# A change to a kernel

A Trainium2 kernel in raw Bass. Each change is traced through the code before it is run; then its result is given, and at the end why.

## The inputs

From the reference program:

~~~python
D_MODEL = 1024
BATCH = 1
SEQ = 512
DEPTH = 2
DEC_BATCH = 8
DEC_SEQ = 8
PAST_LEN = 256
PAGE_SIZE = 128
N_MIXERS = 2
N_A_LAYERS = (DEPTH + 1) // 2
N_B_LAYERS = DEPTH // 2
A_HEADS = 8
A_KDIM = 128
A_VDIM = 256
A_QK_WIDTH = A_HEADS * A_KDIM
A_V_WIDTH = A_HEADS * A_VDIM
A_CHUNK = 32
B_GROUPS = ((128, 1), (512, 4), (2048, 16))
B_HEADS_PER_GROUP = 4
B_HEAD_DIM = 128
B_N_HEADS = len(B_GROUPS) * B_HEADS_PER_GROUP
B_WIDTH = B_N_HEADS * B_HEAD_DIM
B_QBLOCK = 128
ROPE_THETA = 10000.0
EPS = 1e-6
kernel_name = 'hgrn2_dilated_swa_adaln_decode_step'
_drawn_inputs = setup_inputs
def setup_inputs(seed: int = 0) -> dict:
    key = jax.random.key(seed)
    ks = jax.random.split(key, 24)
    nrm = jax.random.normal
    f32 = jnp.float32
    Hg, hd = B_HEADS_PER_GROUP, B_HEAD_DIM
    return {
        'x_prompt': nrm(ks[0], (BATCH, SEQ, D_MODEL), f32),
        'x_sample': nrm(ks[1], (DEC_BATCH, DEC_SEQ, D_MODEL), f32),
        'state_hgrn': 0.5 * nrm(ks[2], (N_A_LAYERS, DEC_BATCH, A_HEADS, A_KDIM, A_VDIM), f32),
        'cache_kv_w128': nrm(ks[3], (N_B_LAYERS, DEC_BATCH, min(128, PAST_LEN), 2, Hg, hd), f32),
        'cache_kv_w512': nrm(ks[4], (N_B_LAYERS, DEC_BATCH, min(512, PAST_LEN), 2, Hg, hd), f32),
        'cache_kv_w2048': nrm(ks[5], (N_B_LAYERS, DEC_BATCH, min(2048, PAST_LEN), 2, Hg, hd), f32),
        'c_prompt': nrm(ks[6], (BATCH, D_MODEL), f32),
        'c_sample': nrm(ks[7], (DEC_BATCH, D_MODEL), f32),
        'norm_w': 1.0 + 0.01 * nrm(ks[8], (DEPTH, D_MODEL), f32),
        'ada_w': 0.5 * D_MODEL ** -0.5 * nrm(ks[9], (DEPTH, D_MODEL, 3 * D_MODEL), f32),
        'ada_b': 0.01 * nrm(ks[10], (DEPTH, 3 * D_MODEL), f32),
        'a_lower_bounds': 0.1 * nrm(ks[11], (DEPTH, A_QK_WIDTH), f32),
        'a_w_in': D_MODEL ** -0.5 * nrm(ks[12], (N_A_LAYERS, D_MODEL, 2 * A_QK_WIDTH + 2 * A_V_WIDTH), f32),
        'a_b_f': 0.1 * nrm(ks[13], (N_A_LAYERS, A_QK_WIDTH), f32),
        'a_g_norm_w': 1.0 + 0.01 * nrm(ks[14], (N_A_LAYERS, A_VDIM), f32),
        'a_w_out': A_V_WIDTH ** -0.5 * nrm(ks[15], (N_A_LAYERS, A_V_WIDTH, D_MODEL), f32),
        'b_w_in': D_MODEL ** -0.5 * nrm(ks[16], (N_B_LAYERS, D_MODEL, 4 * B_WIDTH), f32),
        'b_q_norm_w': 1.0 + 0.01 * nrm(ks[17], (N_B_LAYERS, B_HEAD_DIM), f32),
        'b_k_norm_w': 1.0 + 0.01 * nrm(ks[18], (N_B_LAYERS, B_HEAD_DIM), f32),
        'b_w_out': B_WIDTH ** -0.5 * nrm(ks[19], (N_B_LAYERS, B_WIDTH, D_MODEL), f32),
    }
def setup_inputs(seed=0):
    import zlib
    import numpy as np
    out = dict(_drawn_inputs(seed))
    spreads = {}
    factors = {'cache_kv_w128': 5.913,
     'cache_kv_w512': 8.0,
     'cache_kv_w2048': 8.0,
     'norm_w': 5.781,
     'a_g_norm_w': 8.0,
     'b_q_norm_w': 8.0,
     'b_k_norm_w': 8.0,
     'a_b_f': 3.167}
    for name, (base, spread) in spreads.items():
        noise = np.random.default_rng([zlib.crc32(name.encode()), seed]).standard_normal(out[name].shape)
        drawn = base * np.exp(spread * noise) if base else spread * noise
        out[name] = __import__('jax').numpy.asarray(drawn.astype(out[name].dtype))
    for name, factor in factors.items():
        out[name] = (out[name] * factor).astype(out[name].dtype)
    return out
~~~

## The kernel

This version passes the check below. Parts that the changes do not touch are left out, as marked.

~~~python
from contextlib import ExitStack
import numpy as np
import concourse.bass as bass
from concourse import mybir
F32 = mybir.dt.float32
F32R = mybir.dt.float32r
U8 = mybir.dt.uint8
ALU = mybir.AluOpType
ACT = mybir.ActivationFunctionType
AX_X = mybir.AxisListType.X
P = 128
D = 1024
KD = D // P
TP = 512
DB, DS = 8, 8
TS = DB * DS
T = TP + TS
HT = T // 2
HP = TP // 2
HS = HP + TS
NC_ = DB + 1
# ... lines 22 to 25 left out
CH = TP // P
LEVELS = (1, 2, 4, 8, 16, 32, 64)
MASKED = 5
BL = 32
NB = CH + 1
XS = 8
BH, BHD = 12, 128
BW = BH * BHD
GH = 4
# ... lines 35 to 40 left out
KVS = 5
TICKETS = 6
def perm(ap):
    return ap.rearrange("p (i q r) -> p r q i", q=4, r=4)
def quarters(ap):
    return ap.rearrange("p (r q i) -> p r q i", r=4, q=4)
# ... lines 47 to 95 left out
        self.eng, self.sem, self.n = eng, sem, 0
# ... lines 97 to 100 left out
def program(nc, I, O):
    with ExitStack() as ctx:
        def sb(name, shape, dt=F32, stack=ctx):
            return stack.enter_context(nc.sbuf_tensor(name, shape, dt))
        def sem(name):
            return ctx.enter_context(nc.semaphore(name))
# ... lines 107 to 113 left out
        oz_low = sb("oz_low", [P, 2 * AH, T], F32R, stack=in_place)
        in_place.close()
        oz = sb("oz", [P, 2 * AH, T])
        ident = sb("ident", [P, P])
        ones = sb("ones", [P, P])
        eps = sb("eps", [P, 1])
        ada = sb("ada", [P, 2, 3 * KD, NC_])
# ... lines 121 to 131 left out
        PJ = ctx.enter_context(nc.psum_tensor("PJ", [P, 4, 512], F32))
        X = ctx.enter_context(nc.psum_tensor("X", [P, 4, 512], F32))
# ... lines 134 to 141 left out
        raw_split = sem("raw_split")
        raw_used = sem("raw_used")
        hi_done = sem("hi_done")
        pj_ready = sem("pj_ready")
        pj_read = [sem("pj_read0"), sem("pj_read1")]
# ... lines 147 to 182 left out
        parked1, unparked1, y_t, y_read = (sem(x) for x in "parked1 unparked1 y_t y_read".split())
        y_out = [sem("y_out0"), sem("y_out1")]
# ... lines 185 to 207 left out
        split_no = {}
# ... lines 209 to 251 left out
        OUT1 = ATT0 + 12 * GH
# ... lines 253 to 271 left out
        def parts_of(key):
            i = split_no[key][0] % SPLITS
            nk, width = stream[index[key]][2:4]
            return [w[:, i, 0:nk * width].rearrange("p (k c) -> p k c", k=nk) for w in (w_hi, w_lo)]
# ... lines 276 to 299 left out
        def begin(t):
            if t >= 2:
                wait_read(nc.tensor, t - 2)
            return t % 2
# ... lines 304 to 307 left out
        def project_T(t, key, ks=range(KD), cut=HT):
            nc.tensor.wait_ge(raw_split, split_no[key][0] + 1)
            s = begin(t) if 0 in ks else t % 2
            wh, wl = parts_of(key)
# ... lines 312 to 319 left out
        def row_passes(tile, k, wh, wl):
            rows = slice(tile * P, tile * P + P)
# ... lines 322 to 427 left out
        def norm_square(eng, xT, sq, k):
            if k >= 2:
                eng.wait_ge(sq_sum, 3 + k - 1)
            slot = min(k, 1)
            pairs = ((quarters(sq[:, slot, 0:TP]), perm(xT[:, k, 0:TP])), (sq[:, slot, TP:T], xT[:, k, TP:T]))
            for out, x in pairs:
                if eng is nc.scalar:
                    ins = eng.activation(out, x, ACT.Square)
                else:
                    ins = eng.tensor_tensor(out, x, x, ALU.mult)
# ... lines 438 to 463 left out
        def amplify(m):
            dve = nc.vector
            seqs = lambda ap: ap.rearrange("p (b t) -> p b t", b=DB)
# ... lines 467 to 470 left out
        def second_norm_dve(dve, chain):
# ... lines 472 to 497 left out
            for low_seqs in (h_lo[:, :, TP:T], h_hi[:, :, T:T + TS]):
                ins = dve.tensor_tensor(low_seqs, xa[:, :, TP:T], h_hi[:, :, TP:T].bitcast(F32), ALU.subtract)
# ... lines 500 to 502 left out
        def first_norm_pe(n):
# ... lines 504 to 508 left out
            slot = (0, 2, 0, 2, 3)[n]
# ... lines 510 to 512 left out
        def first_pe(pe):
            pe.wait_ge(s_x[0], 32)
            for k in range(KD):
# ... lines 516 to 519 left out
                rows, seqs = x_turned(k)
# ... lines 521 to 554 left out
        def first_tickets(pe, k):
            pe.wait_ge(n_hx, k + 1)
            pe.wait_ge(n_lo, k + 1)
            for t in range(2):
                pe.wait_ge(raw_split, t + 1)
                wh, wl = parts_of(("w", 0, t))
# ... lines 561 to 593 left out
        def first_dve(dve, chain):
# ... lines 595 to 612 left out
            for k in range(KD):
                dve.wait_ge(x_t, k + 1)
                rows, seqs = x_turned(k)
# ... lines 616 to 714 left out
        def pool_scan(pool, h):
# ... lines 716 to 718 left out
            seqs = lambda ap: ap[:, TP:T].rearrange("p (n t) -> p n t", t=DS)
            nc.gpsimd.tensor_tensor(qz[:, b, :, 0:DS], seqs(qe[:, b]), seqs(q_[:, b]), ALU.mult).then_inc(qe_done, 1)
            nc.gpsimd.tensor_tensor(qe[:, b, 0:TP], qe[:, b, 0:TP], q_[:, b, 0:TP], ALU.mult).then_inc(qe_done, 1)
        def dve_level(dve, h, i):
# ... lines 723 to 730 left out
            else:
                if h >= 1:
                    dve.wait_ge(kt_ready, h)
                seqs = lambda ap: ap[:, TP:T].unsqueeze(1).to_broadcast([P, 2, TS])
# ... lines 735 to 737 left out
        def act_step(act, chain, h):
# ... lines 739 to 745 left out
            def z_sigmoid(h, j):
                act.wait_ge(pj_ready, ticket_w(h, 4 + j) + 1)
# ... lines 748 to 753 left out
            if new:
# ... lines 755 to 757 left out
                act.wait_ge(pj_ready, ticket_w(h, 0) + 1)
# ... lines 759 to 774 left out
            if h == AH:
# ... lines 776 to 778 left out
                for i in (6, 7):
                    for s0_, s1_, t0_, t1_ in level_blocks(i):
                        ins = act.activation(at[s0_:s1_, :, t0_:t1_], wide_at(i)[s0_:s1_], ACT.Copy)
                ins.then_inc(at_done, 1)
            if h > AH:
                oz_hi(14, 16)
            if new:
                act.wait_ge(pj_ready, ticket_w(h, 1) + 1)
                if h >= 1:
                    act.wait_ge(b_done, h)
                act.activation(halves(fg[:]), pj(1), ACT.Sigmoid, bias=bf[:, h:h + 1]).then_inc(pj_read[1], 1)
# ... lines 790 to 796 left out
                act.wait_ge(pj_ready, ticket_w(h, 2) + 1)
                act.activation(v_[:, b, 0:CH, :].rearrange("p c v -> p (c v)"),
                               PJ[:, 0:2, :].rearrange("p e n -> p (e n)"), ACT.Copy).then_inc(pj_read[0], 1)
            if scan:
                act.wait_ge(kt_ready, g + 1)
                act.activation(kr[:].rearrange("p c k -> p (c k)"), X[:, 3, :], ACT.Copy).then_inc(kr_done, 1)
                if new:
                    level_exps(4, 5)
                if h == AH:
                    act.wait_ge(up_ready, g + 1)
                    act.wait_ge(sp_out, 16 * g)
                    act.activation(sc[:, 0], X[:, 0, 0:ADV], ACT.Copy).then_inc(at_done, 1)
                act.wait_ge(orow_ready, g + 1)
                act.activation(orow[:], X[:, 2, 0:ADV], ACT.Copy).then_inc(orow_done, 1)
# ... lines 811 to 813 left out
                act.activation(os_[:], X[:, 2, 384:512].rearrange("p (j t) -> p j t", j=2), ACT.Copy).then_inc(os_done, 1)
            if new:
                level_exps(5 if scan else 6, XS)
            if new:
                act.wait_ge(pj_ready, ticket_w(h, 3) + 1)
# ... lines 819 to 821 left out
                if h < AH - 1:
                    act.wait_ge(raw_used, 4 + 4 * h)
                    act.activation(adr[:], PJ[:, 3, :], ACT.Copy).then_inc(adr_done, 1)
# ... lines 825 to 833 left out
            if h == AH:
                act.wait_ge(gram_read, 3 * g + 2)
                for q in range(4):
                    r = slice(BL * q, BL * q + BL)
                    ins = act.activation(at[r, :, r], atd[r, 0:CH], ACT.Copy)
                ins.then_inc(at_done, 1)
                oz_hi(12, 14)
            if scan:
                act.wait_ge(up_read, g + 1)
                act.dma_start(O["hgrn_prompt"][0, 0, g], sc[:, CH - 1, :]).then_inc(sp_out, 16)
                act.wait_ge(ub_read, g + 1)
                act.dma_start(O["hgrn_sample"][0, :, g].rearrange("b k v -> k b v"), s0[:, g % 2]).then_inc(s0_out[g % 2], 16)
# ... lines 846 to 852 left out
        def dve_gram(dve, chain, g, group):
# ... lines 854 to 856 left out
            if group < 2:
                for i in range(max(3 * group, 1), 3 * group + 3):
                    n = NB if i <= 3 else CH
                    ins = dve.copy_predicated(atd[:, 0:n], lev[:, i - 1, :].unsqueeze(1).to_broadcast([P, n, BL]),
# ... lines 861 to 863 left out
            else:
# ... lines 865 to 870 left out
                for x in range(2):
                    r = slice(BL * x, BL * x + BL)
                    ins = dve.tensor_copy(atz[r, x], atd[r, CH])
                for i in (6, 7) if g < AH - 1 else ():
                    for s0_, s1_, t0_, t1_ in level_blocks(i):
                        ins = dve.tensor_copy(at[s0_:s1_, :, t0_:t1_], wide_at(i)[s0_:s1_])
            ins.then_inc(gram_read, 1)
            dve.wait_ge(gram_read, 3 * g + group + 1)
        def dve_sub(dve, h, i):
# ... lines 880 to 889 left out
            else:
                for ap, o, n in ((b_[:, 0:TP], d[:, 0:TP], P), (b_[:, TP:T], d[:, TP:T], DS)):
                    bb, oo = (y.rearrange("p (c t) -> p c t", t=n) for y in (ap, o))
                    ins = dve.tensor_tensor(oo, bb[:, :, n - 1:n].to_broadcast([P, bb.shape[1], n]), bb, ALU.subtract)
                ins.then_inc(sub_done, 1)
        def dve_step(dve, chain, h):
# ... lines 896 to 903 left out
            def z_gate(h, j):
                dve.wait_ge(z_sig, 2 * h + j + 1)
                dve.tensor_tensor(halves(oz[:, 2 * h + j, :]), pj(j), halves(oz[:, 2 * h + j, :]),
                                  ALU.mult).then_inc(pj_read[j], 1)
            if new:
                dve.wait_ge(q_sig, h + 1)
                dve.tensor_tensor(halves(q_[:, b]), pj(0), halves(q_[:, b]), ALU.mult).then_inc(pj_read[0], 1)
# ... lines 911 to 928 left out
            if new:
# ... lines 930 to 934 left out
                dve.tensor_scalar(k_[:, b], fg[:], -1.0, 1.0, ALU.mult, ALU.add).then_inc(k_done, 1)
# ... lines 936 to 940 left out
            def masked_keys():
# ... lines 942 to 944 left out
                dve.tensor_tensor(kz[:], X[:, bank, c0:c0 + P].unsqueeze(1).to_broadcast(kz_in),
                                  seqm[:].unsqueeze(2).to_broadcast(kz_in), ALU.mult).then_inc(kz_done, 1)
            gram()
            if new:
                dve.wait_ge(g_done, h + 1)
                dve.tensor_tensor_scan(b_[:], reset[:], fg[:], 0.0, ALU.mult, ALU.add).then_inc(b_done, 1)
                dve.wait_ge(b_done, h + 1)
                for i in range(8):
# ... lines 953 to 959 left out
                    if i == 1:
                        dve.wait_ge(eb_done, h + 1)
                        dve.tensor_copy(dl[:, b, 0:CH], qe[:, b, P - 1:TP:P])
                        dve.tensor_copy(dl[:, b, CH:], qe[:, b, TP + DS - 1:T:DS]).then_inc(dl_done, 1)
# ... lines 964 to 970 left out
            if scan:
# ... lines 972 to 978 left out
                for c in range(1, CH):
                    ins = dve.scalar_tensor_tensor(out=sc[:, c], in0=sc[:, c - 1], scalar=dl[:, gb, c:c + 1],
# ... lines 981 to 984 left out
                ins.then_inc(up_read, 1)
# ... lines 986 to 995 left out
            def new_states(banks, done):
                dve.wait_ge(ua_ready, g + 1)
                for r in banks:
                    for m in range(2):
                        n = r % 2 * 4 + r // 2 * 2 + m
                        ins = dve.scalar_tensor_tensor(out=s0[:, gb, n], in0=s0[:, gb, n],
# ... lines 1002 to 1004 left out
                ins.then_inc(done, 1)
# ... lines 1006 to 1015 left out
        def dve_residual(dve, chain, layer, t, m, xT, yg):
            s = t % 2
            dve.wait_ge(pj_ready, t + 1)
            gate = ada[:, layer, 2 * KD + m, 0:1]
            y, ys, x = PJ[:, 2 * s:2 * s + 2, 0:HP], PJ[:, 2 * s + 1, HP:HS], xT[:, m, 0:TP]
            pairs = [(y, halves(x))]
            if layer:
                y = y.rearrange("p e (r q i) -> p e r q i", r=2, q=4)
                pairs = [(y[:, r // 2, r % 2], perm(x)[:, r]) for r in range(4)]
            for y, x in pairs:
                dve.scalar_tensor_tensor(out=x, in0=y, scalar=gate, in1=x, op0=ALU.mult, op1=ALU.add)
            seqs = lambda ap: ap.rearrange("p (b t) -> p b t", b=DB)
            chain(dve.tensor_tensor(seqs(yg[:, s]), seqs(ys),
                                    ada[:, layer, 2 * KD + m, 1:].unsqueeze(2).to_broadcast([P, DB, DS]), ALU.mult))
            dve.tensor_tensor(xT[:, m, TP:T], xT[:, m, TP:T], yg[:, s], ALU.add).then_inc(pj_read[s], 1)
# ... lines 1031 to 1068 left out
        def pe_turn_seq_keys(pe, g):
# ... lines 1070 to 1074 left out
            pe.transpose(X[:, bank, c0:c0 + P], kh[:, TP:T + TS], ident[:]).then_inc(kt_ready, 1)
# ... lines 1076 to 1111 left out
        def pe_new_states(pe, g):
            for m in range(2):
                for r in range(4):
                    rows = slice(32 * r, 32 * r + 32)
# ... lines 1116 to 1221 left out
        def pe_out(pe, name, m, blocks):
            layer, nk = (0, 8) if name == "out0" else (1, 6)
            t = (OUT0, OUT1)[layer] + m
            for n in blocks:
                if n % nk == 0:
                    pe.wait_ge(raw_split, split_no[(name, m, n // nk)][0] + 1)
                if n == 0:
                    begin(t)
                if m == 0:
                    pe.wait_ge(ol_done, 2 * AH * layer + n + 1)
                wh, wl = parts_of((name, m, n // nk))
                blk = n if layer == 0 else n % 3 * GH + n // 3
                lo = oz_low[:, blk, :]
                for i, (a, b) in enumerate(((wh, o_hi(n)), (wh, lo), (wl, o_hi(n)))):
                    for e, (x, z) in enumerate(((0, HP), (HP, T))):
                        last = pe.matmul(PJ[:, 2 * (t % 2) + e, 0:z - x], a[:, n % nk, :], b[:, x:z],
# ... lines 1238 to 1240 left out
            if blocks and blocks[-1] == 2 * nk - 1:
                last.then_inc(pj_ready, 1)
        def o_hi(n):
            return h_flat[n // 8][:, n % 8 * T:(n % 8 + 1) * T]
        def oz_hi(n0, n1):
            act = nc.scalar
            act.wait_ge(pj_ready, OUT0)
            for n in range(n0, n1):
                act.wait_ge(fin_done, n + 1)
                act.activation(o_hi(n), oz[:, n, :], ACT.Copy).then_inc(oh_done, 1)
        def oz_lo(n0, n1):
            for n in range(n0, n1):
                nc.vector.wait_ge(oh_done, n + 1)
                nc.vector.tensor_tensor(oz_low[:, n, :], oz[:, n, :], o_hi(n).bitcast(F32),
# ... lines 1255 to 1264 left out
        tail = oz[:].rearrange("p a b -> p (a b)")[:, BH * T:]
        tail_at = [0]
        def in_tail(*shape):
# ... lines 1268 to 1270 left out
            assert tail_at[0] <= (2 * AH - BH) * T
# ... lines 1272 to 1279 left out
        rows = sb("rows", [P, 2, CH + 1, 2, BHD], stack=st2)
# ... lines 1281 to 1287 left out
        kvc = sb("kvc", [P, KVS, DB, BHD], stack=st2)
        kcT = sb("kcT", [P, DB, P], stack=st2)
        pz = sb("pz", [P, 4, DB, 32], stack=st2)
# ... lines 1291 to 1295 left out
        qs = in_tail(DB, 32)
# ... lines 1297 to 1325 left out
        masks_raw = p0_all
        n0, n12 = 2 * P, 2 * P
        masks = ((m0, masks_raw[:, 0:n0], I["c_mask0"]),
                 (m12[:].rearrange("p g k -> p (g k)"), masks_raw[:, n0:n0 + n12], I["c_mask12"]),
                 (ms_, masks_raw[:, n0 + n12:n0 + n12 + MS], I["c_masks"]))
        xpark1 = nc.dram_tensor("xpark1", (P, KD * T), F32, kind="Internal").ap()
        st3 = ExitStack()
# ... lines 1333 to 1338 stand in the diff
        TILE_AT = (0, TP - 320, TP - 192, TP)
        SEG = (0, 192, 512, MS)
        GROUP_OF = (0, 1, 1, 2)
        kv_total, kv_count = [], [0] * KVS
        def kv_tile(j, i):
            return (8 * j + i) % KVS
        def kv_load(sp, j, i):
# ... lines 1346 to 1352 left out
            slot = m % KVS
            src = I[CACHES[n]][0, :, :, side, j, :].rearrange("b k c -> k b c")
            if n == 3:
                parts = [(kvc[16 * x:16 * x + 16, slot], src[x:PAST:16]) for x in range(DS)]
            else:
                k0 = P * (n == 2)
                parts = [(kvc[:, slot], src[k0:k0 + P])]
            for dst, ap in parts:
                sp.dma_start(dst, ap).then_inc(kv_in[slot], 16)
        def kv_value(j, i):
            m = 8 * j + i
            return 16 * sum(DS if x % 4 == 3 else 1 for x in range(m % KVS, m + 1, KVS))
        def store_rows(sp, side, g, j, tiles, done):
            name = ("kv128", "kv512", "kv2048")[g]
            out = O[name + "_prompt"][0, 0, :, side, j, :]
# ... lines 1368 to 1371 left out
            out = O[name + "_sample"][0, :, :, side, j, :].rearrange("b t c -> (b t) c")
            sp.dma_start(out, tiles[0:TS, CH, :]).then_inc(done, 16)
        def store_k(sp, j, g):
            w = 3 * j + g
            sp.wait_ge(rows_done, 3 * w + 3)
            store_rows(sp, 0, g, j, rows[:, w % 2, :, 1, :], k_out[w % 2])
        def store_v(sp, j):
            sp.wait_ge(v0_done, j + 1)
            sp.wait_ge(pj_read[1], (ticket_a(j, 7)) // 2 + 1)
            sp.dma_start(O["kv128_prompt"][0, 0, :, 1, j, :], vr[:, 0, CH - 1, :]).then_inc(v_out, 16)
            sp.dma_start(O["kv128_sample"][0, :, :, 1, j, :].rearrange("b t c -> (b t) c"), vr[0:TS, 0, CH, :]).then_inc(v_out, 16)
            for g in (1, 2):
                store_rows(sp, 1, g, j, vr[:, g], v_out)
        after = {}
        def at_piece(key, ahead, what, *args):
            after.setdefault(index[key] + ahead, []).append((what, args))
        for j in range(GH):
# ... lines 1389 to 1394 left out
            for i in range(5, 8):
                at_piece(("a", j, 11), min(i - 2, 5) if j < GH - 1 else 3, kv_load, j, i)
            if j < GH - 1:
# ... lines 1398 to 1401 left out
        def chunk_in(j, g, c):
# ... lines 1403 to 1405 left out
            elif j == 0 and g == 0:
                out = PJ[:, 2 * c:2 * c + 2, 0:256]
            else:
                out = PJ[:, bank, :].rearrange("p (t f) -> p t f", t=2)
            return out.rearrange("p t (s c) -> p t s c", s=2)
        def seq_rows(j, g):
            return X[:, 2, 0:256] if j == 0 and g == 0 else PJ[:, 2, 0:256]
        def rope_act(act, chain, j, g, c):
# ... lines 1414 to 1417 left out
            else:
                act.wait_ge(pj_ready, ticket_a(j, 2 * g + c // 2) + 1)
# ... lines 1420 to 1428 left out
            for x in range(2 * n):
                ins = act.activation(sq_[0:p, x * BHD:(x + 1) * BHD],
                                     chunk_in(j, g, c)[:, x // 2, x % 2, :], ACT.Square,
                                     accum_out=ssum[0:p, u % 2, x:x + 1])
            chain(ins)
# ... lines 1434 to 1436 left out
        def rope_dve(dve, chain, j, g, c):
# ... lines 1438 to 1445 left out
            done = (a_xn, pj_read[0], seq_xn)[c]
            dve.tensor_tensor(xn, chunk_in(j, g, c), rr[0:p, u % 2, 0:2 * n].rearrange("p (t s) -> p t s", t=n)
                              .unsqueeze(3).to_broadcast([p, n, 2, BHD]), ALU.mult).then_inc(done, 1)
# ... lines 1449 to 1452 left out
            dst = rows[0:p, w % 2, t0:t0 + n]
            dve.tensor_tensor(dst, xn, tcos[0:p, t0:t0 + n], ALU.mult).then_inc(a_cos, 1)
            dve.wait_ge(a_cos, u + 1)
        def wait_xn(eng, j, g, c):
            if c == 1:
                wait_read(eng, ticket_a(j, 2 * g))
            else:
                eng.wait_ge(a_xn if c == 0 else seq_xn, 3 * j + g + 1)
        def rope_pool(pool, j, g, c):
# ... lines 1462 to 1475 left out
            nc.gpsimd.tensor_tensor(out, out, ra[0:p, 0:n * 256], ALU.add).then_inc(rows_done, 1)
        def rows_k(pe, j, t, tile, kk, first):
            key = ("a", j, t + kk)
            pe.wait_ge(raw_split, split_no[key][0] + 1)
# ... lines 1480 to 1495 left out
        def pe_first_rows(pe):
# ... lines 1497 to 1508 left out
            for k in range(KD):
                if k == 3:
                    turn_late_ada(pe)
                if k % 4 == 0:
                    pe.wait_ge(raw_split, split_no[("a", 0, k // 4)][0] + 1)
# ... lines 1514 to 1525 left out
            last.then_inc(pj_ready, 1)
# ... lines 1527 to 1532 left out
            last.then_inc(pj_ready, 1)
        def pe_rows_23s(pe, j, t):
# ... lines 1535 to 1541 left out
            for tile in (3, 4):
                rows_k(pe, j, t, tile, 1, False).then_inc(pj_ready, 1)
        def pe_v0_rows(pe, j):
# ... lines 1545 to 1548 left out
            pe.transpose(X[:, 1, 0:P], vt0[:, TP:TP + P], ident[:]).then_inc(v0_t, 1)
# ... lines 1550 to 1783 left out
        def act_attention(act, chain, j):
            a, old = j - 1, j > 0
            def qkt(g):
# ... lines 1787 to 1795 left out
                act.activation(qkT[:, g, :, TP:T], X[:, 2, 0:2 * P].rearrange("p (s t) -> p s t", s=2)[:, :, 0:TS],
                               ACT.Copy).then_inc(qkt_read, 1)
            def rows_out(a):
                act.wait_ge(vc_used, a + 1)
                act.activation(prow.rearrange("p g c -> p (g c)"), X[:, 2, 0:3 * P], ACT.Copy).then_inc(prow_done, 1)
            def pt_out(a, i):
# ... lines 1802 to 1805 left out
                act.activation(pt_flat[:, x0:x0 + (2 * TP if i else 7 * P)],
                               X[:, 0:2, :].rearrange("p e n -> p (e n)")[:, 0:(2 * TP if i else 7 * P)],
                               ACT.Copy).then_inc(pt_read, 1)
            def kt(n):
# ... lines 1810 to 1812 left out
                act.activation(kcT[:].rearrange("p (e b) k -> p e (b k)", e=2), X[:, 0:2, :], ACT.Copy).then_inc(kc_read, 1)
            def exps(g):
                act.wait_ge(s_max, 3 * j + g + 1)
                for r in range(CH):
# ... lines 1817 to 1820 left out
                    ins = act.activation(x, x, ACT.Exp, scale=SCALE, bias=low, accum_out=total)
                ins.then_inc(s_exp, 1)
# ... lines 1823 to 1827 left out
            def z_sigmoid(k):
                act.wait_ge(pj_ready, ticket_a(j, k) + 1)
                act.activation(halves(oz[:, (k - 9) * GH + j, :]), pj(k), ACT.Sigmoid).then_inc(za_sig, 1)
            def vt0_out():
                act.wait_ge(pj_ready, ticket_a(j, 8) + 1)
# ... lines 1833 to 1837 left out
                act.activation(vt0[:, TP:T], PJ[:, 1, HP:HS], ACT.Copy).then_inc(pj_read[0], 1)
            def v0_out():
                act.wait_ge(v0_t, j + 1)
                act.activation(vr[:, 0, 0:CH, :], X[:, 0, :].rearrange("p (t c) -> p t c", c=P), ACT.Copy)
                act.activation(vr[0:TS, 0, CH, :], X[0:TS, 1, 0:P], ACT.Copy).then_inc(v0_done, 1)
# ... lines 1843 to 1848 left out
            def pts_out(a):
# ... lines 1850 to 1852 left out
                act.activation(pts[0:TS], X[0:TS, 2, 4 * TS:7 * TS].rearrange("p (n t) -> p n t", n=3),
                               ACT.Copy).then_inc(pts_read, 1)
            def o1_hi(n0, n1):
                for n in range(n0, n1):
                    act.wait_ge(pj_ready, OUT1)
                    act.wait_ge(o_read, n + 1)
                    act.wait_ge(os1_read, n // 3 + 1)
                    act.activation(o_hi(n), oz[:, n % 3 * GH + n // 3, :], ACT.Copy).then_inc(oh_done, 1)
            for k in range(12 if j < GH - 1 else 8):
# ... lines 1862 to 1865 left out
                elif 7 <= k <= 8:
                    if k == 7:
# ... lines 1868 to 1871 left out
                        act.wait_ge(pj_ready, ticket_a(j, 6) + 1)
                        for g in range(2):
                            ins = act.activation(vr[:, 1 + g, 0:CH, :], PJ[:, 0:2, :].rearrange(
                                "p e (t g c) -> p g (e t) c", g=2, c=P)[:, g], ACT.Copy)
                        ins.then_inc(pj_read[0], 1)
                        act.wait_ge(pj_ready, ticket_a(j, 7) + 1)
# ... lines 1878 to 1947 left out
        def dve_attention(dve, chain, j):
            a, old = j - 1, j > 0
            def mask(g):
# ... lines 1951 to 1954 left out
                if g == 0:
                    for t0, t1, c0 in ((0, 1, P), (1, CH, 0)):
                        ins = dve.scalar_tensor_tensor(
# ... lines 1958 to 1960 left out
                else:
                    x = p12[:, g - 1]
                    parts = ((nm[:, g], x),)
                    ins = dve.scalar_tensor_tensor(
                        out=x, in0=m12[:, g - 1, :].unsqueeze(1).to_broadcast([P, CH, P]), scalar=NEG,
                        in1=X[:, 1 + g, :].rearrange("p (r k) -> p r k", k=P), op0=ALU.mult, op1=ALU.add)
                ins.then_inc(s_mask, 1)
                dve.wait_ge(s_mask, 3 * j + g + 1)
                for low, x in parts:
                    ins = dve.tensor_reduce(out=low, in_=x, axis=AX_X, op=ALU.max, negate=True)
# ... lines 1971 to 1973 left out
            def mask_s(jj, g):
# ... lines 1975 to 1980 left out
                dve.scalar_tensor_tensor(out=x, in0=ms_[:, c0:c1], scalar=NEG, in1=s_rows(g),
                                         op0=ALU.mult, op1=ALU.add).then_inc(ss_mask, 1)
# ... lines 1983 to 1985 left out
            def weigh(n, nmx, w, low, n_max, maxes, done):
# ... lines 1987 to 1989 left out
                dve.tensor_tensor(w, low.unsqueeze(1).to_broadcast([n, 3, low.shape[1]]), nmx, ALU.subtract).then_inc(done, 1)
# ... lines 1991 to 2002 left out
            def z_gate(k):
                dve.wait_ge(za_sig, 3 * j + k - 8)
                z = halves(oz[:, (k - 9) * GH + j, :])
                dve.tensor_tensor(z, pj(k), z, ALU.mult).then_inc(pj_read[k % 2], 1)
                wait_read(dve, ticket_a(j, k))
            def scale_p():
# ... lines 2009 to 2011 left out
                dve.tensor_tensor(swap_z[:, 0:4 * CH].rearrange("p (t r) -> p t r", t=CH), of_t.unsqueeze(2).to_broadcast([P, CH, 4]),
                                  cx[:, 0].unsqueeze(1).to_broadcast([P, CH, 4]), ALU.mult).then_inc(swap_in, 1)
                dve.tensor_tensor(p12[:], p12[:], cx[:, 1:3].unsqueeze(3).to_broadcast([P, 2, CH, P]),
                                  ALU.mult).then_inc(p_scaled, 1)
            def stats_in():
# ... lines 2017 to 2020 left out
                dve.tensor_tensor(swap_z[:].rearrange("p (r x) -> p r x", r=4),
                                  nat.rearrange("p s t -> p (s t)").unsqueeze(1).to_broadcast(shape),
                                  of_r.unsqueeze(2).to_broadcast(shape), ALU.mult).then_inc(swap_in, 1)
            def stats_out():
# ... lines 2025 to 2027 left out
                dve.tensor_tensor(picked, X[:, 2, 384:384 + 8 * CH].rearrange("p (x t) -> p x t", t=CH),
                                  of_t.unsqueeze(1).to_broadcast(shape), ALU.mult).then_inc(swap_read, 1)
# ... lines 2030 to 2032 left out
            def scale_p0(a):
# ... lines 2034 to 2036 left out
                dve.tensor_tensor(picked, X[:, 0, 384:384 + 4 * CH].rearrange("p (t r) -> p t r", t=CH),
                                  of_r.unsqueeze(1).to_broadcast(shape), ALU.mult).then_inc(swap_read, 1)
                dve.wait_ge(swap_read, 2 * a + 2)
                chain(dve.tensor_reduce(out=cx0, in_=picked, axis=AX_X, op=ALU.add))
                for t0, t1, c0 in ((0, 1, P), (1, CH, 0)):
                    x = p0[:, t0:t1, c0:]
                    ins = dve.tensor_tensor(x, x, cx0[:, t0:t1].unsqueeze(2).to_broadcast([P, t1 - t0, 2 * P - c0]), ALU.mult)
                ins.then_inc(p_scaled, 1)
# ... lines 2045 to 2047 left out
            def seq_scale(a):
# ... lines 2049 to 2051 left out
                for g in range(3):
                    x = ps_[:, SEG[g]:SEG[g + 1]]
                    ins = dve.tensor_scalar(x, x, cxs[:, g:g + 1], None, ALU.mult)
                ins.then_inc(ps_scaled, 1)
            def gate_seqs(a):
                dve.wait_ge(os_turned, a + 1)
                z = oz[:, a:BH:GH, TP:T]
                dve.tensor_tensor(z, z, X[:, 2, 0:3 * TS].rearrange("p (g t) -> p g t", g=3),
                                  ALU.mult).then_inc(os1_read, 1)
            def o1_lo(n0, n1):
                for n in range(n0, n1):
                    dve.wait_ge(oh_done, 2 * AH + n + 1)
                    blk = n % 3 * GH + n // 3
                    dve.tensor_tensor(oz_low[:, blk, :], oz[:, blk, :], o_hi(n).bitcast(F32),
                                      ALU.subtract).then_inc(ol_done, 1)
            for k in range(12 if j < GH - 1 else 8):
# ... lines 2068 to 2077 left out
                elif k == 7:
                    add_halves(AH + 4 * j + 3, PJ[:, 2, 0:256], seq_sum, vr[0:TS, 1:3, CH, :])
# ... lines 2080 to 2116 left out
            if j == GH - 1:
# ... lines 2118 to 2124 left out
                split_lo(("out1", 0, 0))
# ... lines 2126 to 2129 left out
                split_lo(("out1", 0, 1))
# ... lines 2131 to 2136 left out
                split_lo(("out1", 1, 0))
# ... lines 2138 to 2144 left out
                o1_lo(6, BH)
        def attention_tables(dve, chain):
# ... lines 2147 to 2149 left out
            for s in range(2):
                for x in range(2):
                    w, w2 = (qkw[:, s, y * h:(y + 1) * h].unsqueeze(1).to_broadcast([P, CH + 1, h]) for y in (x, 1 - x))
# ... lines 2153 to 2165 left out
        def pe_y(pe, m):
            wait_read(pe, OUT1 + m)
            if m >= 2:
                pe.wait_ge(y_read, m - 1)
            bank = 2 * (m % 2)
            for t in range(CH):
                pe.transpose(X[:, bank, t * P:(t + 1) * P], xT2[:, m, t * P:(t + 1) * P], ident[:])
            pe.transpose(X[:, bank + 1, 0:P], xT2[:, m, T - P:T], ident[:]).then_inc(y_t, 1)
        def act_y(act, m):
            act.wait_ge(y_t, m + 1)
            bank = 2 * (m % 2)
            if m >= 2:
                act.wait_ge(y_out[m % 2], 32 * (m // 2))
            act.activation(yr[:, m % 2, 0:CH, :], X[:, bank, :].rearrange("p (t f) -> p t f", t=CH), ACT.Copy)
            act.activation(yr[TS:P, m % 2, CH, :], X[TS:P, bank + 1, 0:P], ACT.Copy).then_inc(y_read, 1)
        def store_y(act, m):
            act.wait_ge(y_read, m + 1)
            f = slice(m * P, (m + 1) * P)
            act.dma_start(O["y_prompt"][0, :, f].rearrange("(t p) f -> p t f", p=P),
# ... lines 2185 to 2190 stand in the diff
            x_tiles = I["x_prompt"][0].rearrange("(t p) f -> p t f", p=P)
            sp.dma_start(ident[:], I["c_ident"]).then_inc(s_ident, 16)
            sp.dma_start(x_row[:, 0:CH, 0:D // 2], x_tiles[:, :, 0:D // 2]).then_inc(s_x[0], 16)
            sp.dma_start(x_row[0:TS, CH, :], I["x_sample"].rearrange("b t f -> (b t) f")).then_inc(s_x[0], 16)
            sp.dma_start(x_row[:, 0:CH, D // 2:D], x_tiles[:, :, D // 2:D]).then_inc(s_x[1], 16)
            def first_ada_in(c):
                for q in range(4):
                    sp.dma_start(pre[:, 4 * c + q, :].rearrange("p (k c) -> p k c", k=2),
                                 cols(adaw[0], 2 * q, 2, c * 512, 512)).then_inc(pre_in[c], 16)
            first_ada_in(0)
            for n, (key, src, nk, width, freed) in enumerate(stream):
# ... lines 2202 to 2244 left out
                    wait_read(sp, OUT0 + 7)
                    sp.dma_start(xpark1, xT1[:].rearrange("p k t -> p (k t)")).then_inc(parked1, 16)
                for what, args in after.get(n, ()):
                    what(sp, *args)
                if key == ("out1", 1, 1):
                    sp.wait_ge(os1_read, GH)
                    sp.wait_ge(k_out[0], 80 * 6)
# ... lines 2252 to 2259 stand in the diff
            nc.gpsimd.memset(eps[:], EPS).then_inc(ones_done, 1)
            nc.gpsimd.memset(scT[:], 0.0).then_inc(ones_done, 1)
            for n in range(3):
                s = n % 2 * 2
                pool.wait_ge(n_sq, 2 * n + 2)
                nc.gpsimd.tensor_tensor(nsq[:, s], nsq[:, s], nsq[:, s + 1], ALU.add).then_inc(sq_sum, 1)
            pool.wait_ge(n_ms, 5)
# ... lines 2267 to 2269 left out
            nc.gpsimd.tensor_tensor(twice[:], ident[:, 0:TS], ident[:, TS:P], ALU.add).then_inc(ones_done, 1)
            for h in range(AH + 1):
                if h < AH:
                    pool_scan(pool, h)
                if 1 <= h <= AH - 2:
                    pool.wait_ge(sq_done, h)
                    nc.gpsimd.tensor_tensor(sq0[:, 0], sq0[:, 0], sq0[:, 1], ALU.add).then_inc(sum_done, 1)
# ... lines 2277 to 2284 left out
            for j in range(GH):
# ... lines 2286 to 2288 left out
                for g in range(3):
# ... lines 2290 to 2292 left out
                    nc.gpsimd.tensor_copy(qs[:, :, 0:DS], qkT[:, g, 0, TP:T].rearrange("p (b t) -> p b t", b=DB)).then_inc(qs_done, 1)
        @block.scalar
        def _(act):
# ... lines 2296 to 2316 left out
                split_hi(("a", 0, kk))
            second_norm_act(act, chain)
            act.wait_ge(parked1, 16)
            for j in range(GH):
                act_attention(act, chain, j)
            for m in range(KD):
                split_out(split_hi, "out1", m)
# ... lines 2324 to 2331 stand in the diff
            dve.wait_ge(c_sig, 1)
            dve.tensor_tensor(c_sg[:], c_sg[:], c_row[:], ALU.mult).then_inc(c_silu, 1)
            dve.wait_ge(c_t, 1)
            dve.wait_ge(ones_done, 3)
            dve.tensor_copy(scT[:, :, 0:NC_], X[:, 3, 0:KD * NC_].rearrange("p (k n) -> p k n", k=KD)).then_inc(c_sb, 1)
            first_dve(dve, chain)
            split_lo(("w", 0, 2))
# ... lines 2339 to 2348 left out
            for m in range(KD):
# ... lines 2350 to 2360 left out
                dve_residual(dve, chain, 0, OUT0 + m, m, xT1, yg)
# ... lines 2362 to 2367 left out
                    add_square(nsq1, m)
            second_norm_dve(dve, chain)
            dve.wait_ge(tab_done, 1)
            dve.wait_ge(parked1, 16)
            dve.memset(rows[TS:P, :, CH], 0.0)
            for j in range(GH):
                dve_attention(dve, chain, j)
# ... lines 2375 to 2381 stand in the diff
            for _ in range(WARM):
                pe.matmul(X[:, 0, 0:P], ones[:], ones[:], start=True, stop=True)
            pe.wait_ge(c_silu, 1)
            pe.wait_ge(s_ident, 16)
            for k in range(KD):
                last = pe.transpose(X[:, 3, k * NC_:(k + 1) * NC_], c_sg[:, k * P:(k + 1) * P], ident[0:NC_, 0:NC_])
            last.then_inc(c_t, 1)
# ... lines 2389 to 2393 left out
            out0_units(16)
            for m in range(1, KD):
                pe_out(pe, "out0", m, range(8 if m == 1 else 0, 16))
            norm_pe(nsq1, 0)
            late_ada(range(0, 2))
            norm_pe(nsq1, 1)
            late_ada(range(2, 4))
# ... lines 2401 to 2411 stand in the diff
OUTPUTS = (("y_prompt", (1, TP, D)), ("y_sample", (DB, DS, D)),
           ("hgrn_prompt", (1, 1, AH, ADK, ADV)), ("hgrn_sample", (1, DB, AH, ADK, ADV)),
           ("kv128_prompt", (1, 1, 128, 2, GH, BHD)), ("kv128_sample", (1, DB, DS, 2, GH, BHD)),
           ("kv512_prompt", (1, 1, TP, 2, GH, BHD)), ("kv512_sample", (1, DB, DS, 2, GH, BHD)),
           ("kv2048_prompt", (1, 1, TP, 2, GH, BHD)), ("kv2048_sample", (1, DB, DS, 2, GH, BHD)))
def kernel(**inputs):
    import concourse.bacc as bacc
    from concourse.bass_utils import run_bass_kernel_spmd
    nc = bacc.Bacc("TRN2", target_bir_lowering=False, num_devices=1)
    arrays, I, O = {}, {}, {}
    given = {name: np.ascontiguousarray(inputs[name]) for name in INPUTS}
    given.update(constants())
    for name, a in given.items():
        arrays[f"in_{name}_dram"] = a
        I[name] = nc.dram_tensor(f"in_{name}_dram", a.shape, mybir.dt.from_np(a.dtype), kind="ExternalInput").ap()
    for name, shape in OUTPUTS:
        O[name] = nc.dram_tensor(f"out_{name}_dram", shape, F32, kind="ExternalOutput").ap()
    program(nc, I, O)
    got = run_bass_kernel_spmd(nc, [arrays], core_ids=[0]).results[0]
    return tuple(got[f"out_{name}_dram"] for name, _ in OUTPUTS)
~~~

## The check

Each version is built for the chip and then run in the instruction-level simulator with its race detector on. The run must end, and the outputs must be finite and agree with the reference within bounds. A version can fail by a data race, a semaphore race, a deadlock, NaN or inf, wrong values, a read of memory that it has not written, or a refusal by the build. The simulator fills memory that was never written with NaN and refuses most reads of bytes that still belong to an earlier tile.

## Change 1, to the kernel above

~~~diff
--- before.py
+++ after.py
@@ -1333,6 +1333,7 @@
         xT2 = sb("xT2", [P, KD, T], stack=st3)
         yg2 = sb("yg2", [P, 2, TS], stack=st3)
         yr = sb("yr", [P, 2, CH + 1, P], stack=st3)
+        xe = sb("xe", [P, TP], stack=st3)
         st3.close()
         SCALE = BHD ** -0.5
         CACHES = ("cache_kv_w128", "cache_kv_w512", "cache_kv_w512", "cache_kv_w2048")
@@ -2185,6 +2186,62 @@
                          yr[:, m % 2, 0:CH, :]).then_inc(y_out[m % 2], 16)
             act.dma_start(O["y_sample"][:, :, f].rearrange("b t f -> (b t) f"),
                          yr[TS:P, m % 2, CH, :]).then_inc(y_out[m % 2], 16)
+        LAST = KD - 1
+        def pe_last_column(pe):
+            t = OUT1 + LAST
+            begin(t)
+            for e, x, z in ((1, HP, T), (0, 0, HP)):
+                for n in range(BH):
+                    if n % 6 == 0 and e:
+                        pe.wait_ge(raw_split, split_no[("out1", LAST, n // 6)][0] + 1)
+                    wh, wl = parts_of(("out1", LAST, n // 6))
+                    lo = oz_low[:, n % 3 * GH + n // 3, :]
+                    for i, (a, b) in enumerate(((wh, o_hi(n)), (wh, lo), (wl, o_hi(n)))):
+                        last = pe.matmul(PJ[:, 2 * (t % 2) + e, 0:z - x], a[:, n % 6, :], b[:, x:z],
+                                         start=(n == 0 and i == 0), stop=(n == BH - 1 and i == 2))
+                last.then_inc(pj_ready, 1)
+                if e:
+                    pe_y(pe, LAST - 1)
+            for part, banks in ((0, 0), (1, 1)):
+                pe.wait_ge(pj_read[1], (OUT1 + LAST) // 2 + part + 1)
+                if part == 0:
+                    pe.wait_ge(y_read, LAST - 1)
+                for n in range(2):
+                    r = END_R[part] + n
+                    last = pe.transpose(X[:, part, n * P:(n + 1) * P], xe[:, r * P:(r + 1) * P], ident[:])
+                if part == 0:
+                    last = pe.transpose(X[0:TS, part, 2 * P:3 * P], xT2[:, LAST, TP:T], ident[:])
+                last.then_inc(y_t, 1)
+        END_R = (2, 0)
+        def dve_last_column(dve, chain):
+            t, gate = OUT1 + LAST, ada[:, 1, 2 * KD + LAST, 0:1]
+            s = t % 2
+            chain(dve.tensor_copy(quarters(xe[:]), perm(xT2[:, LAST, 0:TP])))
+            for part, e in enumerate((1, 0)):
+                dve.wait_ge(pj_ready, t + part + 1)
+                r = END_R[part]
+                x = xe[:, r * P:(r + 2) * P]
+                ins = dve.scalar_tensor_tensor(out=x, in0=PJ[:, 2 * s + e, 0:HP], scalar=gate, in1=x,
+                                               op0=ALU.mult, op1=ALU.add)
+                if part == 0:
+                    seqs = lambda ap: ap.rearrange("p (b t) -> p b t", b=DB)
+                    chain(dve.tensor_tensor(seqs(yg2[:, s]), seqs(PJ[:, 2 * s + 1, HP:HS]),
+                                            ada[:, 1, 2 * KD + LAST, 1:].unsqueeze(2).to_broadcast([P, DB, DS]), ALU.mult))
+                    ins = dve.tensor_tensor(xT2[:, LAST, TP:T], xT2[:, LAST, TP:T], yg2[:, s], ALU.add)
+                ins.then_inc(pj_read[s], 1)
+        def act_last_column(act):
+            slot = LAST % 2
+            act.wait_ge(y_out[slot], 32 * (LAST // 2))
+            for part, r in enumerate(END_R):
+                act.wait_ge(y_t, LAST + part + 1)
+                ins = act.activation(yr[:, slot, r:r + 2, :], X[:, part, 0:2 * P].rearrange("p (r f) -> p r f", r=2), ACT.Copy)
+                if part == 0:
+                    ins = act.activation(yr[0:TS, slot, CH, :], X[0:TS, part, 2 * P:3 * P], ACT.Copy)
+                ins.then_inc(y_read, 1)
+        def store_last(eng, part, q):
+            f, r, slot = slice(LAST * P, KD * P), END_R[part], LAST % 2
+            rows = O["y_prompt"][0, :, f].rearrange("(i q r) f -> q i r f", q=4, r=4)
+            eng.dma_start(rows[q][:, r:r + 2], yr[32 * q:32 * q + 32, slot, r:r + 2, :]).then_inc(y_out[slot], 16)
         block = ctx.enter_context(nc.Block())
         @block.sync
         def _(sp):
@@ -2252,8 +2309,16 @@
                     sp.wait_ge(k_out[1], 80 * 6)
                     sp.wait_ge(v_out, 192 * GH)
                     sp.dma_start(xT2[:].rearrange("p k t -> p (k t)"), xpark1).then_inc(unparked1, 16)
-            for x in range(2):
-                sp.wait_ge(y_out[x], 32 * (KD // 2))
+            sp.wait_ge(y_read, LAST + 1)
+            sp.dma_start(O["y_sample"][:, :, LAST * P:].rearrange("b t f -> (b t) f"),
+                         yr[0:TS, LAST % 2, CH, :]).then_inc(y_out[LAST % 2], 16)
+            for q in range(4):
+                store_last(sp, 0, q)
+            sp.wait_ge(y_read, LAST + 2)
+            store_last(sp, 1, 2)
+            store_last(sp, 1, 3)
+            sp.wait_ge(y_out[0], 32 * (KD // 2))
+            sp.wait_ge(y_out[1], 32 * (KD // 2 - 1) + 16 * 9)
         @block.gpsimd
         def _(pool):
             nc.gpsimd.memset(ones[:], 1.0).then_inc(ones_done, 1)
@@ -2324,8 +2389,10 @@
                 if m:
                     act_y(act, m - 1)
                     store_y(act, m - 1)
-            act_y(act, KD - 1)
-            store_y(act, KD - 1)
+            act_last_column(act)
+            for q in range(2):
+                act.wait_ge(y_read, LAST + 2)
+                store_last(act, 1, q)
         @block.vector
         def _(dve):
             chain = Count(dve, dve_ch)
@@ -2375,7 +2442,9 @@
             dve.wait_ge(unparked1, 16)
             for m in range(KD):
                 split_out(split_lo, "out1", m)
-                dve_residual(dve, chain, 1, OUT1 + m, m, xT2, yg2)
+                if m < LAST:
+                    dve_residual(dve, chain, 1, OUT1 + m, m, xT2, yg2)
+            dve_last_column(dve, chain)
         @block.tensor
         def _(pe):
             pe.wait_ge(ones_done, 1)
@@ -2401,11 +2470,11 @@
             for j in range(GH):
                 pe_attention(pe, j)
             pe_last(pe)
-            for m in range(KD):
+            for m in range(LAST):
                 pe_out(pe, "out1", m, range(BH))
                 if m:
                     pe_y(pe, m - 1)
-            pe_y(pe, KD - 1)
+            pe_last_column(pe)
 INPUTS = ("x_prompt", "x_sample", "state_hgrn", "cache_kv_w128", "cache_kv_w512", "cache_kv_w2048", "c_prompt",
           "c_sample", "norm_w", "ada_w", "ada_b", "a_lower_bounds", "a_w_in", "a_b_f", "a_g_norm_w", "a_w_out",
           "b_w_in", "b_q_norm_w", "b_k_norm_w", "b_w_out")
~~~

### Trace

1. Inventory, in diff order.
 - Allocation: `xe`, [128, 512] F32 (2048 bytes per partition), the last buffer on `st3`.
 - `pe_last_column`: PJ banks 2s+1 then 2s, `pj_ready`; `pe_y(pe, LAST - 1)` in the middle; transposes into X banks 0 and 1; `y_t`.
 - `dve_last_column`: `xe`, `yg2`, `xT2[:, 7]`, `pj_read[s]`.
 - `act_last_column`: X banks 0 and 1 to `yr` slot 1, `y_read`. `store_last`: quarter stores, `y_out[1]`.
 - Sync tail: `y_sample`, six stores, two final waits.
 - Scalar tail: last column and two stores. Vector and tensor loops: column 7 goes to the new helpers.

2. Ticket parity. LAST = 7, t = OUT1 + 7, OUT1 = ATT0 + 48. `store_v` pairs `pj_read[1]` with `(ticket_a(j, 7)) // 2 + 1`, and `z_gate` uses `pj_read[k % 2]`, so k = 7 is an odd ticket and ATT0 is even. Then t is odd and s = 1. Before it, `pj_ready` is t; the halves raise it to t+1 and t+2, and the vector engine waits `t + part + 1`: equal. `pj_read[1]` reaches t//2+1 and t//2+2; PE waits `(OUT1 + LAST) // 2 + part + 1`: the same numbers.

3. Is the half order consistent? PE takes e = 1 first: columns 256 to 576, 320 wide, into PJ bank 3. Then e = 0: columns 0 to 256, into bank 2. The residual order is (r q i), so e = 1 holds r = 2, 3 and the sequences, and e = 0 holds r = 0, 1. END_R = (2, 0) agrees. The vector engine reads bank 3 while PE fills bank 2; these are distinct banks. Each half starts at n = 0, i = 0 with `start=True`, in its own bank, which fits the Trainium skill's PSUM page, where a clearing matmul affects only its bank. Weight waits for n = 0 and 6 occur in the e = 1 pass and cover the e = 0 pass.

4. Is `xe` written before its use? `quarters(xe[:])` receives `perm(xT2[:, 7, 0:TP])` under `chain`, after `unparked1`. Column r·128 + q·32 + i holds token 16i + 4q + r. Part 0 updates columns 256 to 512, part 1 columns 0 to 256. PE transposes r = 2, 3 after the first `pj_read[1]` increment and r = 0, 1 after the second. That increment sits on the last instruction of each part; for part 0 that is the sequence add, after the `xe` update in the vector FIFO. The bytes that `xe` shares with earlier stacks depend on unprinted allocations. Growth is 2 KiB on an overlaid stack, and no total can be formed.

5. Operand legality. `pe.transpose(X[0:TS, part, 2 * P:3 * P], xT2[:, LAST, TP:T], ident[:])` has input [128, 64] and output [64, 128]. Bank 0 takes columns 0 to 384 of 512. All dtypes are F32. The ScalarE copy of rows 0:64 goes to `yr[0:TS, 1, CH]`, which matches.

6. X banks by hand, for column outputs. `pe_y(m)` uses `bank = 2 * (m % 2)` and bank + 1.
 - m = 0: banks 0, 1, no wait.
 - m = 2: banks 0, 1 again, `pe.wait_ge(y_read, m - 1)` = 1, meaning `act_y(0)` has read them.
 - m = 5: banks 2, 3, wait 4, meaning `act_y(3)` is done.
 - m = 6, now called between the halves: banks 0, 1, wait 5, meaning `act_y(4)` is done. It raises `y_t` to 7.
 `act_y(act, 6)` then reads `X[:, 0, :]` and `X[TS:P, 1, 0:P]` and raises `y_read` to 7.

7. The new transposes. Part 0 writes `X[:, 0, 0:128]`, `X[:, 0, 128:256]` and `X[0:64, 0, 256:384]`. These are the bytes `act_y(6)` reads. The guard is `pe.wait_ge(y_read, LAST - 1)`, which is 6. Six increments come from `act_y(0)` to `act_y(5)`; `act_y(6)` is the seventh. The wait is one short for bank 0. Part 1 writes `X[:, 1, 0:256]`, also read by `act_y(6)`, with no `y_read` wait of its own.

8. Does another wait supply that order? Part 0 also waits on `pj_read[1]`, incremented by the vector engine in `dve_last_column`. Its printed waits are `pj_ready` and its chain; neither comes from ScalarE after `act_y(6)`. The ScalarE loop at m = 7 runs `split_out(split_hi, "out1", m)` before `act_y(act, m - 1)`, so the `raw_split` chain reaches only work ahead of the read. `begin(t)` concerns ticket t−2, read by the vector engine. `pe_y(6)` itself waits `y_read` 5. Nothing orders the read of X banks 0 and 1 before the transposes.

9. How close is it in time? Between `pe_y(6)` and part 0 lie the 36 matmuls of e = 0, so ScalarE often finishes first. But if ScalarE is held in `act.wait_ge(y_out[m % 2], 32 * (m // 2))` (96 on slot 0 for m = 6), PE can overwrite column 6. The PSUM page also makes simultaneous TensorE and ScalarE access to one bank and quadrant an error. Time is no order for a race detector.

10. ScalarE tail. `act_last_column` waits `y_out[1]` ≥ 96, the stores of columns 1, 3 and 5, then `y_t` 8 and 9. PE's counts are 7 after `pe_y(6)`, then 8, 9. It raises `y_read` to 8 and 9. Sync waits 8 before part 0's stores and 9 before part 1's; ScalarE waits 9. Slot 1 is free when written.

11. Stores. Destination `(i q r)` gives token 16i + 4q + r, and the source partition is 32q + i: they agree. Part 0 has four stores, part 1 has q = 2, 3 on sync and 0, 1 on ScalarE, plus one `y_sample`: nine in all. The final wait 96 + 144 = 240 matches. `y_out[0]` ends at 4 × 32 = 128. Sync adds to `y_out[1]` only after ScalarE passed its wait of 96, so no wait is met by the wrong increment.

12. Weighing. Values, counts and layout hold and nothing can deadlock on the printed waits. The fault is the reuse of X banks 0 and 1 with `y_read` ≥ 6 where 7 is needed. It is missing on every schedule as an ordering, even when the timing happens to be kind. The forecast is a data race between the tensor engine's new transposes and `act_y(6)`'s reads.

Verdict before the run: it fails with a data race (chance of passing: 4 in 100).

### Result

The version failed with a data race.

~~~text
PsumBankConflict: PSUM bank conflict (core 0): PE WRITE(X) and the earlier Activation READ(X) both use PSUM bank 4, partitions 0-31, and nothing orders them: the earlier instruction is Activation instruction #853 and engine PE is only synchronized with Activation instructions through #852.
Prior Instruction I-2916 : ACT Activation wait:S[y_out0]>=96 out=[dt.float32@yr_set:[[1280, 128], [1, 512]]] in=[dt.float32@X_set:[[2048, 128], [1, 512]], 0, 1, 0] func=ActivationFunctionType.Copy 
Current Instruction I-15539 :  PE Matmult wait:S[y_read]>=6 out=[dt.float32@X_set:[[2048, 128], [1, 128]]] in=[dt.float32@ident_set:[[128, 128], [1, 128]], dt.float32@xe_set+256:[[512, 128], [1, 128]]] start_tensor_calc=True stop_tensor_calc=True is_transpose=True tile_size=(128, 128) tile_position=(0, 0) 
~~~

## Trying a fix

Step 7 found this fault. The PE transpose I-15539, reading `xe` from element 256, waits only `y_read`>=6. Activation #853, I-2916, is the bank 0 read in `act_y(6)`; PE is synchronized through #852. X bank 0 is PSUM bank 4. Count seven is needed.

~~~diff
--- before.py
+++ after.py
@@ -2206,5 +2206,5 @@
                 pe.wait_ge(pj_read[1], (OUT1 + LAST) // 2 + part + 1)
                 if part == 0:
-                    pe.wait_ge(y_read, LAST - 1)
+                    pe.wait_ge(y_read, LAST)
                 for n in range(2):
                     r = END_R[part] + n
~~~

The seventh `y_read` increment follows both reads of `act_y(6)`, and PE order carries the wait to part 1's writes in bank 1. ScalarE reaches it after `pe_y(6)` raises `y_t` to 7, needing only older stores, so no cycle forms. The counts 8 and 9, the nine stores and the final 240 still agree. The remaining risk is a hidden fault in the untested tail, such as the quarter stores; a pass is likely. Chance of passing: 90 in 100.

The patched version passed the check.

The pass confirms the order in the simulator; the patched version was not run on a chip. The patch cures the fault with one count, and gives up only the overlap of the new transposes with `act_y(6)`'s reads, which was the fault. No other printed wait needs mending. The forecast's "needing only older stores" omits `split_out(split_hi, "out1", m)`, which stands before `act_y(act, m - 1)` and whose body is left out; the pass shows that it does not block.

## Why change 1 failed

Two engines may not use one PSUM bank and quadrant without an order between them. The rule is the check's own, and the Trainium skill's PSUM page gives the reason: such an overlap raises `PSUM_COLLISION` and spoils reads. Before the change, `pe_y(7)` used banks 2 and 3, so a `y_read` of 6 matched their last reader, `act_y(5)`. The new transposes go to banks 0 and 1, whose last reader is `act_y(6)`, but the count stayed at 6. A chip can be harmed when timing is unkind (not run).

The trace in hindsight. The trace's forecast was right. Steps 7 and 8 decided it, and both conclusions hold.

Step 6, "m = 0: banks 0, 1, no wait": `wait_read(pe, OUT1 + m)` stands there; only the `y_read` wait is absent. Step 7, "`X[:, 1, 0:256]`, also read by `act_y(6)`": that read covers only `X[TS:P, bank + 1, 0:P]`, rows 64 to 127, columns 0 to 127.

Step 2's parity leaned on the left-out `ticket_a` and `ATT0`, and step 4 left the space of `xe` open. The patched version's pass supports both in the simulator.

To carry over. When a special last iteration reuses fixed PSUM banks instead of the loop's alternating pair, recount which earlier read last used those banks and make sure that a wait reaches an increment that follows that read.
